# A change to a kernel

A Trainium2 kernel in Tile. Each change is traced through the code before it is run; then its result is given, and at the end why.

## The inputs

From the reference program:

~~~python
D_MODEL = 1024
BATCH = 1
SEQ = 512
DEPTH = 1
D_SC = 512
SC_KERNEL = 3
D_POOL = 512
POOL_WINDOWS = (2, 4, 8, 16)
N_POOL_GROUPS = 4
POOL_GROUP = D_POOL // N_POOL_GROUPS
POOL_OUT_GROUP = D_MODEL // N_POOL_GROUPS
D_CONF = 512
CONF_KERNEL = 31
N_DIFF_HEADS = 4
DIFF_HEAD_DIM = 64
D_DIFF_QK = N_DIFF_HEADS * 2 * DIFF_HEAD_DIM
D_DIFF_V = N_DIFF_HEADS * 2 * DIFF_HEAD_DIM
Q_BLOCK = 128
N_BRANCHES = 4
N_IN = 3 * D_SC + D_POOL + 2 * D_CONF + 2 * D_DIFF_QK + D_DIFF_V + N_BRANCHES * D_MODEL
D_FF = 2816
FFN_KERNEL = 3
EPS = 1e-6
kernel_name = "hybrid_parallel_gated_mixers"
_first_inputs = setup_inputs
_narrow_inputs = setup_inputs
~~~

The reference program's inputs, by name, type and shape:

~~~text
x: float32 [1, 512, 1024]
mix_norm: float32 [1, 1024]
w_in: float32 [1, 1024, 8704]
sc_conv: float32 [1, 3, 512]
sc_out: float32 [1, 512, 1024]
pool_w: float32 [1, 4, 128, 256]
pool_scale: float32 [1, 1024]
conf_conv: float32 [1, 31, 512]
conf_conv_b: float32 [1, 512]
conf_ln_g: float32 [1, 512]
conf_ln_b: float32 [1, 512]
conf_out: float32 [1, 512, 1024]
q_norm: float32 [1, 64]
k_norm: float32 [1, 64]
lambda_q1: float32 [1, 64]
lambda_k1: float32 [1, 64]
lambda_q2: float32 [1, 64]
lambda_k2: float32 [1, 64]
diff_subln: float32 [1, 128]
diff_out: float32 [1, 512, 1024]
w_o: float32 [1, 1024, 1024]
ffn_norm: float32 [1, 1024]
ffn_up: float32 [1, 1024, 5632]
ffn_conv: float32 [1, 3, 5632]
ffn_down: float32 [1, 2816, 1024]
~~~

## The kernel

This version passes the check below.

~~~python
import math
from contextlib import ExitStack
import concourse.bass as bass
import concourse.tile as tile
from concourse import mybir
from concourse._compat import with_exitstack
from concourse.masks import make_identity
F32 = mybir.dt.float32
F32R = mybir.dt.float32r
AF = mybir.ActivationFunctionType
ALU = mybir.AluOpType
AX = mybir.AxisListType
P = 128
T = 512
D = 1024
KD = D // P
HEADS = 4
HD = 64
DFF = 2816
NP = DFF // P
WINDOWS = (2, 4, 8, 16)
CK = 31
EPS = 1e-6
LAM_INIT = 0.8 - 0.6 * math.exp(0.0)
CW = 1024
TW = T + 16
GW = T + CK - 1
MID = 35
LEAD = 96
TAIL = 120
UPC = CW // P
AHEAD = 2
STEP = 13
TAP0 = 32
TAP1 = 560
VLAG = 8
OLAG = 8
WARM = 8
START = 2
PIECES = 4
PLAG = 8
NLAG = 11
ALAG = 6
HP = 0
RLAG = 6
QLAG = 24
MANUAL = []
LAG = 20
NEG = -1.0e30
COLS = {}
_n = 0
for _name, _w in (
    ("mix_norm", 8), ("ffn_norm", 8), ("sc_conv", 12), ("conf_conv", 4 * CK), ("conf_b", 4),
    ("ln_g", 4), ("ln_b", 4), ("pool_scale", 8), ("q_norm", 1), ("k_norm", 1), ("subln", 1),
    ("lam", 4 * HD), ("ffn_conv", 3 * 2 * NP),
):
    COLS[_name] = _n
    _n += _w
NCOLS = _n
NG = 16
@with_exitstack
def hybrid_layer_kernel(ctx: ExitStack, tc: tile.TileContext, xT: bass.AP, w: bass.AP, cols: bass.AP, out: bass.AP):
    nc = tc.nc
    const = ctx.enter_context(tc.tile_pool(name="const", bufs=1))
    big = ctx.enter_context(tc.tile_pool(name="big", bufs=1))
    wp = ctx.enter_context(tc.tile_pool(name="wp", bufs=3))
    mid = ctx.enter_context(tc.tile_pool(name="mid", bufs=MID))
    tmp = ctx.enter_context(tc.tile_pool(name="tmp", bufs=10))
    wide = ctx.enter_context(tc.tile_pool(name="wide", bufs=4))
    sm = ctx.enter_context(tc.tile_pool(name="sm", bufs=4))
    psum = ctx.enter_context(tc.tile_pool(name="psum", bufs=8, space=bass.MemoryType.PSUM))
    def bank(name):
        return psum.tile([P, T], F32, tag="bank", name=name)
    def t2(name, dt=F32):
        return tmp.tile([P, TW], dt, tag="tmp", name=name)[:, :T]
    def m2(name, dt=F32R):
        return mid.tile([P, T], dt, tag="mid", name=name)
    def padded(name, n, pool=tmp, tag="tmp", width=TW):
        t = pool.tile([P, width], F32, tag=tag, name=name)
        nc.gpsimd.memset(t[:, :n], 0.0)
        return t
    chunks = []
    n_chunks = w.shape[0]
    early = []
    def fetch(c, pieces=1):
        raw = wp.tile([P, CW], F32, tag="raw", name=f"wr{c}", bufs=2)
        for i in range(pieces):
            s = slice(i * CW // pieces, (i + 1) * CW // pieces)
            nc.sync.dma_start(raw[:, s], w[c][:, s])
        return raw
    def load_chunk(pieces=1):
        c = len(chunks)
        raw = early.pop(0) if early else fetch(c)
        hi = wp.tile([P, CW], F32R, tag="whi", name=f"wh{c}", bufs=3)
        lo = wp.tile([P, CW], F32R, tag="wlo", name=f"wl{c}", bufs=3)
        with tc.high_priority(HP):
            for i in range(pieces):
                s = slice(i * CW // pieces, (i + 1) * CW // pieces)
                nc.scalar.copy(hi[:, s], raw[:, s])
                nc.vector.tensor_tensor(out=lo[:, s], in0=raw[:, s], in1=hi[:, s].bitcast(F32), op=ALU.subtract)
        chunks.append((hi, lo))
    events = []
    state = {"unit": 0}
    def at(u, f):
        events.append((u, len(events), f))
        events.sort(key=lambda e: e[:2])
    def after(d, f):
        at(state["unit"] + d, f)
    def unit(width=1):
        u = state["unit"]
        state["unit"] += width
        while events and events[0][0] <= u:
            events.pop(0)[2]()
        c, o = divmod(u, UPC)
        while len(chunks) <= min(c + AHEAD, n_chunks - 1):
            load_chunk()
        s = slice(o * P, (o + width) * P)
        return chunks[c][0][:, s], chunks[c][1][:, s]
    def mm3(ps, a, b, start, stop):
        nc.tensor.matmul(ps, a[0], b[0], start=start, stop=False)
        nc.tensor.matmul(ps, a[0], b[1], start=False, stop=False)
        nc.tensor.matmul(ps, a[1], b[0], start=False, stop=stop)
    def project(ps, act):
        n = len(act)
        for k in range(n):
            mm3(ps, unit(), act[k], k == 0, k == n - 1)
    def project_pair(names, act):
        n = len(act)
        pss = [bank(x) for x in names]
        ws = [[] for _ in names]
        for i, ps in enumerate(pss):
            for k in range(n):
                ws[i].append(unit())
                if k < n - 1:
                    mm3(ps, ws[i][k], act[k], k == 0, False)
        for i, ps in enumerate(pss):
            mm3(ps, ws[i][n - 1], act[n - 1], n == 1, True)
        return pss
    def split(src, name, scale=None, dst=None):
        hi, lo = dst or (m2(name + "h"), m2(name + "l"))
        if scale is None:
            nc.scalar.copy(hi, src)
            nc.vector.tensor_tensor(out=lo, in0=src, in1=hi.bitcast(F32), op=ALU.subtract)
        else:
            nc.scalar.activation(hi, src, AF.Copy, scale=scale)
            nc.vector.scalar_tensor_tensor(
                out=lo, in0=src, scalar=scale, in1=hi.bitcast(F32), op0=ALU.mult, op1=ALU.subtract)
        return hi, lo
    def tsplit(src, name):
        return split(src, name, dst=(t2(name + "h", F32R), t2(name + "l", F32R)))
    gains = const.tile([P, LEAD], F32, name="gains")[:, :NG]
    ones32 = const.tile([P, P], F32, name="ones32")
    ones = const.tile([P, P], F32R, name="ones")
    ident = const.tile([P, P], F32, name="ident")
    total = const.tile([P, T], F32, name="total")
    mask = const.tile([P, T], F32, name="mask")
    rs = const.tile([P, T], F32, name="rs")
    colt = const.tile([P, NCOLS - NG], F32, name="colt")
    def col(name, i=0, n=1):
        o = COLS[name] + i
        return gains[:, o:o + n] if o < NG else colt[:, o - NG:o - NG + n]
    nc.gpsimd.memset(ones32, 1.0)
    nc.scalar.copy(ones, ones32)
    xin = [big.tile([P, 4, T], F32, tag=f"od{i}", name=f"xin{i}") for i in range(2)]
    hs = big.tile([P, KD, 2, T], F32R, name="hs")
    at_ = [big.tile([P, 4, T], F32R, name=f"at{i}") for i in range(2)]
    xt = [xin[k // 4][:, k % 4, :] for k in range(KD)]
    raw = []
    def raw_in(k):
        raw.append(split(xt[k], f"raw{k}", scale=col("mix_norm", k)))
    nc.sync.dma_start(xt[0], xT[0])
    nc.sync.dma_start(gains, cols[:, :NG])
    early.append(fetch(0, 2))
    nc.sync.dma_start(xt[1], xT[1])
    early.append(fetch(1))
    nc.sync.dma_start(xin[0][:, 2:4, :], xT[2:4].rearrange("k p t -> p k t"))
    nc.sync.dma_start(xin[1], xT[4:8].rearrange("k p t -> p k t"))
    zeros = t2("zeros", F32R)
    nc.vector.memset(zeros.bitcast(F32), 0.0)
    warm = psum.tile([P, T], F32, tag="bank", name="warm")
    for i in range(WARM):
        nc.tensor.matmul(warm, zeros[:, :P], zeros, start=True, stop=True)
    def add_square(total, src, first, name, eng=None):
        q = total if first else t2(name)
        nc.scalar.activation(q, src, AF.Square)
        if not first:
            (eng or nc.vector).tensor_tensor(out=total, in0=total, in1=q, op=ALU.add)
    with tc.manual_schedule(engines={mybir.EngineType.Activation, mybir.EngineType.DVE}):
        raw_in(0)
        load_chunk(PIECES)
        raw_in(1)
        load_chunk(2)
        for k in range(2):
            add_square(total, xt[k], k == 0, f"sq{k}", nc.gpsimd)
    nc.sync.dma_start(colt, cols[:, NG:])
    if MANUAL:
        ctx.enter_context(tc.manual_schedule(engines={getattr(mybir.EngineType, e) for e in MANUAL}))
    epsc = const.tile([P, 1], F32, name="epsc")
    nc.gpsimd.memset(epsc, EPS)
    make_identity(nc, ident)
    nc.gpsimd.memset(mask, 0.0)
    nc.gpsimd.affine_select(
        out=mask[:, T - P:], in_=mask[:, T - P:], pattern=[[-1, P]], base=0, channel_multiplier=1,
        compare_op=ALU.is_ge, fill=NEG)
    inv = const.tile([P, 16], F32, name="inv")
    for i in range(15):
        nc.gpsimd.memset(inv[:, i:i + 1], 1.0 / (i + 1))
    half = const.tile([P, 32 + TAIL], F32, name="half")[:, :32]
    nc.gpsimd.memset(half, -0.5)
    def rsqrt(ps, scale, dst, name):
        v = t2(name + "v")
        nc.scalar.activation(v, ps, AF.Identity, scale=scale, bias=epsc)
        s = t2(name + "s")
        nc.scalar.activation(s, v, AF.Ln)
        nc.scalar.activation(dst, s, AF.Exp, scale=-0.5)
        nc.vector.tensor_tensor(out=s, in0=dst, in1=dst, op=ALU.mult)
        nc.vector.scalar_tensor_tensor(out=s, in0=s, scalar=-0.5, in1=v, op0=ALU.mult, op1=ALU.mult)
        nc.vector.scalar_tensor_tensor(out=dst, in0=s, scalar=1.5, in1=dst, op0=ALU.add, op1=ALU.mult)
        return dst
    def rsqrt_small(sums, scale, n, name):
        v = sm.tile([P, 32], F32, tag="rv", name=f"{name}v")
        nc.vector.tensor_scalar(out=v[:, :n], in0=sums, scalar1=scale, scalar2=EPS, op0=ALU.mult, op1=ALU.add)
        r = sm.tile([P, 32], F32, tag="rr", name=f"{name}r")
        nc.gpsimd.tensor_tensor(out=r[:, :n], in0=v[:, :n], in1=half[:, :n], op=ALU.pow)
        return r
    def colsum(total, name):
        a = tsplit(total, name)
        ps = bank(name)
        nc.tensor.matmul(ps, ones, a[0], start=True, stop=False)
        nc.tensor.matmul(ps, ones, a[1], start=False, stop=True)
        return ps
    rsT = const.tile([P, 4], F32, name="rsT")
    rs2T = const.tile([P, 4], F32, name="rs2T")
    glus = [padded(f"glu{j}", CK - 1, wide, "wide", GW) for j in range(4)]
    def conf_glu(j, pa, pg):
        g = t2(f"g{j}")
        nc.vector.tensor_tensor(out=g, in0=pg, in1=rs, op=ALU.mult)
        nc.scalar.activation(g, g, AF.Sigmoid)
        nc.vector.tensor_tensor(out=g, in0=g, in1=rs, op=ALU.mult)
        nc.vector.tensor_tensor(out=glus[j][:, CK - 1:], in0=pa, in1=g, op=ALU.mult)
    first = [bank(f"ca{i}") for i in range(4)]
    def input_norm():
        ps = bank("ss1")
        for t in range(4):
            nc.tensor.matmul(ps[:, t:t + 1], total[:, t * P:(t + 1) * P], ones32[:, :1], start=True, stop=True)
        r = rsqrt_small(ps[:, :4], 1.0 / D, 4, "r1")
        nc.vector.tensor_copy(rsT, r[:, :4])
        nc.vector.scalar_tensor_tensor(
            out=rs2T, in0=rsT, scalar=1.0 / HD, in1=rsT, op0=ALU.mult, op1=ALU.mult)
        after(RLAG, spread_norm)
    def spread_norm():
        pb = bank("rsb")
        for t in range(4):
            nc.tensor.matmul(
                pb[:, t * P:(t + 1) * P], rsT[:, t:t + 1].broadcast_to([P, P]), ident, start=True, stop=True)
        nc.scalar.copy(rs, pb)
        conf_glu(0, *first[:2])
        conf_glu(1, *first[2:])
    for k in range(KD):
        if k >= 2:
            raw_in(k)
            add_square(total, xt[k], k == 0, f"sq{k}", nc.gpsimd)
        for ps in first:
            mm3(ps, unit(), raw[k], k == 0, k == KD - 1)
    input_norm()
    h = []
    def norm(k):
        t = t2(f"hn{k}")
        nc.vector.scalar_tensor_tensor(
            out=t, in0=xt[k], scalar=col("mix_norm", k), in1=rs, op0=ALU.mult, op1=ALU.mult)
        h.append(split(t, f"h{k}", dst=(hs[:, k, 0, :], hs[:, k, 1, :])))
    for j in range(2, 4):
        pa, pg = bank(f"pa{j}"), bank(f"pg{j}")
        project(pa, raw)
        project(pg, raw)
        conf_glu(j, pa, pg)
    for k in range(KD):
        after(NLAG * k, lambda k=k: norm(k))
    acc31 = [None] * 4
    def tap(j, i):
        wc = col("conf_conv", j * CK + i)
        if i == 0:
            acc31[j] = m2(f"cacc{j}", F32)
            nc.vector.tensor_scalar(
                out=acc31[j], in0=glus[j][:, :T], scalar1=wc, scalar2=col("conf_b", j), op0=ALU.mult, op1=ALU.add)
        else:
            nc.vector.scalar_tensor_tensor(
                out=acc31[j], in0=glus[j][:, i:i + T], scalar=wc, in1=acc31[j], op0=ALU.mult, op1=ALU.add)
    def time_major(name):
        pss = [bank(f"{name}{t}") for t in range(4)]
        for k in range(KD):
            wk = unit(4)
            for t in range(4):
                a = (raw[k][0][:, t * P:(t + 1) * P], raw[k][1][:, t * P:(t + 1) * P])
                mm3(pss[t], a, wk, k == 0, k == KD - 1)
        return pss
    def grouped(a):
        return a.rearrange("p (g d) -> p g d", d=HD)
    def qk_norm(name, pss):
        rows = []
        for t in range(4):
            q = t2(f"{name}q{t}")
            nc.scalar.activation(q, pss[t], AF.Square)
            sums = sm.tile([P, 8], F32, tag="sums", name=f"{name}ss{t}")
            nc.vector.tensor_reduce(out=sums, in_=grouped(q), op=ALU.add, axis=AX.X)
            nc.vector.tensor_scalar(
                out=sums, in0=sums, scalar1=rs2T[:, t:t + 1], scalar2=EPS, op0=ALU.mult, op1=ALU.add)
            nc.gpsimd.tensor_tensor(out=sums, in0=sums, in1=half[:, :8], op=ALU.pow)
            rows.append(sums)
        def apply(t):
            n = m2(f"{name}n{t}", F32)
            nc.vector.scalar_tensor_tensor(
                out=grouped(n), in0=grouped(pss[t]), scalar=rsT[:, t:t + 1],
                in1=rows[t].unsqueeze(2).broadcast_to([P, 8, HD]), op0=ALU.mult, op1=ALU.mult)
            rows[t] = n
        for t in range(4):
            after(ALAG + 2 * t, lambda t=t: apply(t))
        return rows
    def qk_heads(name, rows, gain):
        heads = []
        for i in range(HEADS):
            pt = bank(f"{name}T{i}")
            for t in range(4):
                nc.tensor.transpose(pt[:, t * P:(t + 1) * P], rows[t][:, i * P:(i + 1) * P], ident)
            heads.append(split(pt, f"{name}h{i}", scale=gain))
        return heads
    qg = const.tile([P, 1], F32, name="qg")
    nc.vector.tensor_scalar(out=qg, in0=col("q_norm"), scalar1=HD ** -0.5, scalar2=None, op0=ALU.mult)
    og = const.tile([P, 1], F32, name="og")
    nc.vector.tensor_scalar(out=og, in0=col("subln"), scalar1=1.0 - LAM_INIT, scalar2=None, op0=ALU.mult)
    lamt = t2("lamt")[:, :2 * HD].rearrange("p (a d) -> p a d", d=HD)
    lv = col("lam", 0, 4 * HD).rearrange("p (a d) -> p a d", d=HD)
    for i in range(2):
        nc.vector.tensor_tensor(out=lamt[:, i, :], in0=lv[:, 2 * i, :], in1=lv[:, 2 * i + 1, :], op=ALU.mult)
    lam2 = sm.tile([P, 2], F32, tag="lam2", name="lam2")
    nc.vector.tensor_reduce(out=lam2, in_=lamt, op=ALU.add, axis=AX.X)
    lam = const.tile([P, 1], F32, name="lamc")
    taps = [(j, i) for j in range(4) for i in range(CK)]
    u1, u2 = state["unit"] + TAP0, state["unit"] + TAP1
    for n, (j, i) in enumerate(taps):
        at(u1 + (u2 - u1) * n // len(taps), lambda j=j, i=i: tap(j, i))
    qrows = qk_norm("q", time_major("q"))
    qT, kT = [], []
    after(QLAG, lambda: qT.extend(qk_heads("q", qrows, qg)))
    krows = qk_norm("k", time_major("k"))
    after(QLAG, lambda: kT.extend(qk_heads("k", krows, col("k_norm"))))
    vps = time_major("v")
    od = [big.tile([P, HEADS, T], F32R, tag=f"od{i}", name=f"od{i}") for i in range(2)]
    v = [split(vps[t], f"v{t}", scale=rsT[:, t:t + 1]) for t in range(4)]
    nc.scalar.activation(lam2, lam2, AF.Exp)
    nc.vector.tensor_tensor(out=lam, in0=lam2[:, 0:1], in1=lam2[:, 1:2], op=ALU.subtract)
    nc.vector.tensor_scalar(out=lam, in0=lam, scalar1=LAM_INIT, scalar2=None, op0=ALU.add)
    def scores(i, hd):
        n = (i + 1) * P
        qs = slice(i * P, n)
        sc = [bank(f"sc{i}{hd}{m}") for m in range(2)]
        for a, b, s0, s1 in ((0, 0, True, False), (0, 1, False, False), (1, 0, False, True)):
            for m in range(2):
                r = slice(m * HD, (m + 1) * HD)
                nc.tensor.matmul(sc[m][:, :n], qT[hd][a][r, qs], kT[hd][b][r, :n], start=s0, stop=s1)
        st = sm.tile([P, 4], F32, tag="st", name=f"st{i}{hd}")
        ps = []
        for m in range(2):
            p = t2(f"p{i}{hd}{m}")
            nc.vector.tensor_tensor_reduce(
                out=p[:, :n], in0=sc[m][:, :n], in1=mask[:, T - n:], scale=-1.0, scalar=-NEG, op0=ALU.add, op1=ALU.min,
                accum_out=st[:, m:m + 1])
            nc.scalar.activation(
                p[:, :n], p[:, :n], AF.Exp, bias=st[:, m:m + 1], scale=-1.0, accum_out=st[:, 2 + m:3 + m])
            ps.append(p)
        nc.vector.reciprocal(st[:, 2:4], st[:, 2:4])
        nc.vector.tensor_tensor(out=st[:, 3:4], in0=st[:, 3:4], in1=lam, op=ALU.mult)
        nc.scalar.activation(ps[1][:, :n], ps[1][:, :n], AF.Copy, scale=st[:, 3:4])
        nc.vector.scalar_tensor_tensor(
            out=ps[0][:, :n], in0=ps[0][:, :n], scalar=st[:, 2:3], in1=ps[1][:, :n],
            op0=ALU.mult, op1=ALU.subtract)
        after(LAG, lambda: values(i, hd, ps[0]))
    def values(i, hd, a):
        n = (i + 1) * P
        pt = bank(f"aT{i}{hd}")
        for j in range(i + 1):
            js = slice(j * P, (j + 1) * P)
            nc.tensor.transpose(pt[:, js], a[:, js], ident)
        split(pt[:, :n].rearrange("p (j q) -> p j q", q=P), "",
              dst=tuple(x[:, :i + 1, i * P:n] for x in at_))
        if i == 3:
            after(VLAG, lambda: weighted(hd))
    def weighted(hd):
        po = bank(f"o{hd}")
        vs = slice(hd * P, (hd + 1) * P)
        for j in range(4):
            q = slice(j * P, T)
            mm3(po[:, q], (v[j][0][:, vs], v[j][1][:, vs]), (at_[0][:, j, q], at_[1][:, j, q]), j == 0, j == 3)
        q = t2(f"oq{hd}")
        nc.scalar.activation(q, po, AF.Square)
        a = tsplit(q, f"oq{hd}")
        after(OLAG, lambda: head_out(hd, po, a))
    def head_out(hd, po, a):
        ps = bank(f"os{hd}")
        nc.tensor.matmul(ps, ones, a[0], start=True, stop=False)
        nc.tensor.matmul(ps, ones, a[1], start=False, stop=True)
        r = rsqrt(ps, 1.0 / P, t2(f"or{hd}"), f"or{hd}")
        nc.vector.scalar_tensor_tensor(out=r, in0=po, scalar=og, in1=r, op0=ALU.mult, op1=ALU.mult)
        split(r, "", dst=(od[0][:, hd, :], od[1][:, hd, :]))
    u0 = state["unit"] + START
    for n in range(16):
        at(u0 + STEP * n, lambda n=n: scores(n % 4, n // 4))
    ysc = []
    def sc_in(j):
        pc = bank(f"c{j}")
        project(pc, h)
        c = t2(f"cs{j}")
        nc.scalar.copy(c, pc)
        px = bank(f"x{j}")
        project(px, h)
        u = padded(f"u{j}", 2)
        nc.vector.tensor_tensor(out=u[:, 2:2 + T], in0=px, in1=c, op=ALU.mult)
        nc.scalar.activation(c, u[:, 2:2 + T], AF.Copy, scale=col("sc_conv", j * 3 + 2))
        for i in (1, 0):
            nc.vector.scalar_tensor_tensor(
                out=c, in0=u[:, i:i + T], scalar=col("sc_conv", j * 3 + i), in1=c, op0=ALU.mult, op1=ALU.add)
        pb = bank(f"b{j}")
        project(pb, h)
        nc.vector.tensor_tensor(out=c, in0=pb, in1=c, op=ALU.mult)
        ysc.append(split(c, f"ysc{j}"))
    ypool = []
    def pool_in(g):
        win = WINDOWS[g]
        pp = bank(f"pi{g}")
        project(pp, h)
        x = padded(f"px{g}", 16)
        nc.scalar.copy(x[:, 16:16 + T], pp)
        cur, w2 = x, 1
        while w2 < win:
            nxt = tmp.tile([P, TW], F32, tag="tmp", name=f"ps{g}_{w2}")
            lo = 2 * w2 - 1
            nc.gpsimd.tensor_tensor(
                out=nxt[:, lo:16 + T], in0=cur[:, lo:16 + T], in1=cur[:, lo - w2:16 + T - w2], op=ALU.add)
            cur, w2 = nxt, 2 * w2
        after(PLAG, lambda: pool_out(g, win, x, cur))
    def pool_out(g, win, x, cur):
        o = t2(f"po{g}")
        nc.vector.scalar_tensor_tensor(
            out=o, in0=cur[:, 16:16 + T], scalar=1.0 / win, in1=x[:, 16:16 + T], op0=ALU.mult, op1=ALU.subtract)
        n = win - 1
        e = sm.tile([P, 16], F32, tag="edge", name=f"pe{g}")
        nc.vector.tensor_tensor(out=e[:, :n], in0=cur[:, 16:16 + n], in1=inv[:, :n], op=ALU.mult)
        nc.vector.tensor_tensor(out=o[:, :n], in0=e[:, :n], in1=x[:, 16:16 + n], op=ALU.subtract)
        ypool.append(split(o, f"yp{g}"))
    for j in range(4):
        sc_in(j)
    for g in range(4):
        pool_in(g)
    acc = [None] * KD
    merged = []
    def gate(m, name, keep=False):
        pg = bank(f"gt{name}{m}")
        project(pg, h)
        g = m2(f"sg{name}{m}", F32) if keep else t2(f"sg{name}{m}")
        nc.scalar.activation(g, pg, AF.Sigmoid)
        return g
    def merge(m, py, g, scale=None, first=False, last=False):
        o = m2(f"acc{m}", F32) if first else g
        if scale is None:
            nc.vector.tensor_tensor(out=o, in0=py, in1=g, op=ALU.mult)
        else:
            nc.vector.scalar_tensor_tensor(out=o, in0=py, scalar=scale, in1=g, op0=ALU.mult, op1=ALU.mult)
        if first:
            acc[m] = o
        else:
            nc.vector.tensor_tensor(out=acc[m], in0=acc[m], in1=o, op=ALU.add)
        if last:
            merged.append(split(acc[m], f"mg{m}"))
    def mixed(m, name, act):
        py = bank(f"y{name}{m}")
        project(py, act)
        return py
    for m in range(KD):
        py = mixed(m, "s", ysc)
        merge(m, py, gate(m, "s"), first=True)
    for m in range(KD):
        py = mixed(m, "p", [ypool[m // 2]])
        merge(m, py, gate(m, "p"), scale=col("pool_scale", m))
    ydiff = [(od[0][:, i, :], od[1][:, i, :]) for i in range(HEADS)]
    for m in range(KD):
        py = mixed(m, "d", ydiff)
        merge(m, py, gate(m, "d"))
    yconf = []
    gates = []
    def norm_mean():
        t = t2("cm")
        nc.vector.tensor_tensor(out=t, in0=acc31[0], in1=acc31[1], op=ALU.add)
        for j in (2, 3):
            nc.vector.tensor_tensor(out=t, in0=t, in1=acc31[j], op=ALU.add)
        mu = colsum(t, "mu")
        for j in range(4):
            nc.vector.scalar_tensor_tensor(
                out=acc31[j], in0=mu, scalar=-1.0 / 512, in1=acc31[j], op0=ALU.mult, op1=ALU.add)
            add_square(total, acc31[j], j == 0, f"cv{j}")
    def norm_out():
        rl = rsqrt(colsum(total, "var"), 1.0 / 512, t2("rl"), "rl")
        for j in range(4):
            a = acc31[j]
            nc.vector.tensor_tensor(out=a, in0=a, in1=rl, op=ALU.mult)
            nc.scalar.activation(a, a, AF.Silu, scale=col("ln_g", j), bias=col("ln_b", j))
            yconf.append(split(a, f"yc{j}"))
    for m in range(KD):
        if m == 2:
            while events:
                events.pop(0)[2]()
            norm_mean()
        if m == 4:
            norm_out()
        gates.append(gate(m, "c", True))
    for m in range(KD):
        merge(m, mixed(m, "c", yconf), gates[m], last=True)
    x1 = []
    for m in range(KD):
        x1.append(wide.tile([P, GW], F32, tag="wide", name=f"x1{m}")[:, :T] if m < 4 else m2(f"x1{m}", F32))
        nc.sync.dma_start(x1[m], xT[m])
    x2 = []
    def wo_out(m, ps):
        nc.vector.tensor_tensor(out=x1[m], in0=ps, in1=x1[m], op=ALU.add)
        x2.append(split(x1[m], f"x2{m}", scale=col("ffn_norm", m), dst=(hs[:, m, 0, :], hs[:, m, 1, :])))
        add_square(total, x1[m], m == 0, f"sr{m}")
    pss = project_pair(["wo0", "wo1"], merged)
    for m in range(2):
        wo_out(m, pss[m])
    for m in range(2, KD):
        ps = bank(f"wo{m}")
        project(ps, merged)
        wo_out(m, ps)
    acts = []
    def ffn_conv(ps, p, half):
        u = padded(f"f{p}{half}", 2)
        nc.vector.tensor_tensor(out=u[:, 2:2 + T], in0=ps, in1=rs, op=ALU.mult)
        c = t2(f"fc{p}{half}")
        o = (half * NP + p) * 3
        nc.scalar.activation(c, u[:, 2:2 + T], AF.Copy, scale=col("ffn_conv", o + 2))
        for i in (1, 0):
            nc.vector.scalar_tensor_tensor(
                out=c, in0=u[:, i:i + T], scalar=col("ffn_conv", o + i), in1=c, op0=ALU.mult, op1=ALU.add)
        return c
    for p in range(NP):
        if p == 0:
            pss = project_pair(["fg0", "fu0"], x2)
            rsqrt(colsum(total, "ss2"), 1.0 / D, rs, "r2")
        else:
            pss = [bank(f"fg{p}"), bank(f"fu{p}")]
            for ps in pss:
                project(ps, x2)
        g = ffn_conv(pss[0], p, 0)
        nc.scalar.activation(g, g, AF.Silu)
        u = ffn_conv(pss[1], p, 1)
        nc.vector.tensor_tensor(out=g, in0=g, in1=u, op=ALU.mult)
        home = od if p < 4 else at_ if p < 8 else None
        dst = home and (home[0][:, p % 4, :], home[1][:, p % 4, :])
        acts.append(split(g, f"a{p}", dst=dst))
    for m in range(KD):
        ps = bank(f"dn{m}")
        project(ps, acts)
        o = t2(f"out{m}")
        for c in (slice(0, T),) if m < KD - 1 else (slice(0, T // 2), slice(T // 2, T)):
            nc.vector.tensor_tensor(out=o[:, c], in0=ps[:, c], in1=x1[m][:, c], op=ALU.add)
            nc.sync.dma_start(out[m][:, c], o[:, c])
def _layout(x, mix_norm, w_in, sc_conv, sc_out, pool_w, pool_scale, conf_conv, conf_conv_b, conf_ln_g, conf_ln_b,
            conf_out, q_norm, k_norm, lambda_q1, lambda_k1, lambda_q2, lambda_k2, diff_subln, diff_out, w_o,
            ffn_norm, ffn_up, ffn_conv, ffn_down):
    import numpy as np
    f = np.float32
    xT = np.ascontiguousarray(np.asarray(x, f)[0].T.reshape(KD, P, T))
    def blocks(a):
        a = np.asarray(a, f)
        return a.reshape(a.shape[0] // P, P, a.shape[1] // P, P)
    w_in = np.asarray(w_in, f)[0]
    win = blocks(w_in)
    so, co, do, wo = (blocks(np.asarray(a, f)[0]) for a in (sc_out, conf_out, diff_out, w_o))
    up, dn = blocks(np.asarray(ffn_up, f)[0]), blocks(np.asarray(ffn_down, f)[0])
    pw = np.asarray(pool_w, f)[0]
    parts = []
    def tile_of(b, m):
        parts.extend(b[k, :, m, :] for k in range(b.shape[0]))
    for k in range(KD):
        parts.extend(win[k, :, m, :] for m in (16, 20, 17, 21))
    for j in range(2, 4):
        tile_of(win, 16 + j)
        tile_of(win, 20 + j)
    for c0 in (3072, 3584, 4096):
        parts.extend(w_in[k * P:(k + 1) * P, c0:c0 + 512] for k in range(KD))
    for j in range(4):
        for base in (4, 8, 0):
            tile_of(win, base + j)
    for g in range(4):
        tile_of(win, 12 + g)
    for br, outs in ((0, so), (1, None), (3, do), (2, None)):
        for m in range(KD):
            if br == 2:
                tile_of(win, 36 + br * 8 + m)
                continue
            if outs is None:
                parts.append(pw[m // 2][:, (m % 2) * P:(m % 2 + 1) * P])
            else:
                tile_of(outs, m)
            tile_of(win, 36 + br * 8 + m)
    for m in range(KD):
        tile_of(co, m)
    for m in range(KD):
        tile_of(wo, m)
    for p in range(NP):
        tile_of(up, p)
        tile_of(up, NP + p)
    for m in range(KD):
        tile_of(dn, m)
    stream = np.concatenate(parts, axis=1)
    w = np.ascontiguousarray(stream.reshape(P, -1, CW).transpose(1, 0, 2))
    def chan(v):
        v = np.asarray(v, f)
        return v.reshape(-1, P).T
    def taps(c):
        c = np.asarray(c, f)[0]
        return c.reshape(c.shape[0], -1, P).transpose(2, 1, 0).reshape(P, -1)
    def twice(v):
        v = np.asarray(v, f)[0]
        return np.concatenate([v, v])[:, None]
    lam = np.concatenate([np.asarray(a, f)[0] for a in (lambda_q1, lambda_k1, lambda_q2, lambda_k2)])
    cols = np.concatenate([
        chan(mix_norm), chan(ffn_norm), taps(sc_conv), taps(conf_conv), chan(conf_conv_b), chan(conf_ln_g),
        chan(conf_ln_b), chan(pool_scale), twice(q_norm), twice(k_norm), chan(diff_subln),
        np.broadcast_to(lam, (P, lam.size)), taps(ffn_conv)], axis=1)
    return {"xT": xT, "w": w, "cols": np.ascontiguousarray(cols)}
def kernel(**inputs):
    import numpy as np
    import concourse.bacc as bacc
    from concourse.bass_utils import run_bass_kernel_spmd
    arrays = _layout(**inputs)
    nc = bacc.Bacc("TRN2", target_bir_lowering=False, num_devices=1)
    args = [
        nc.dram_tensor(n, a.shape, mybir.dt.from_np(a.dtype), kind="ExternalInput").ap() for n, a in arrays.items()]
    args.append(nc.dram_tensor("outT", (KD, P, T), F32, kind="ExternalOutput").ap())
    with tile.TileContext(nc) as tc:
        hybrid_layer_kernel(tc, *args)
    r = run_bass_kernel_spmd(nc, [arrays], core_ids=[0])
    o = np.asarray(r.results[0]["outT"])
    return np.ascontiguousarray(o.reshape(D, T).T)[None]
~~~

## The check

Each version is built for the chip and then run in the instruction-level simulator with its race detector on. The run must end, and the outputs must be finite and agree with the reference within bounds. A version can fail by a data race, a semaphore race, a deadlock, NaN or inf, wrong values, a read of memory that it has not written, or a refusal by the build. The simulator fills memory that was never written with NaN and refuses most reads of bytes that still belong to an earlier tile. Tile gives a tile its slot at its first write; tiles of one tag take their slots in the order in which the code first writes them, while other ready work may be reordered; a deadlock over slots is found when the kernel is built.

## Change 1, to the kernel above

~~~diff
--- before.py
+++ after.py
@@ -42,6 +42,8 @@
 NLAG = 11
 ALAG = 6
 HP = 0
+SQ0 = 12
+SQS = 4
 RLAG = 6
 QLAG = 24
 MANUAL = []
@@ -190,8 +192,6 @@
         load_chunk(PIECES)
         raw_in(1)
         load_chunk(2)
-        for k in range(2):
-            add_square(total, xt[k], k == 0, f"sq{k}", nc.gpsimd)
     nc.sync.dma_start(colt, cols[:, NG:])
     if MANUAL:
         ctx.enter_context(tc.manual_schedule(engines={getattr(mybir.EngineType, e) for e in MANUAL}))
@@ -257,12 +257,13 @@
         conf_glu(0, *first[:2])
         conf_glu(1, *first[2:])
     for k in range(KD):
+        at(SQ0 + SQS * k, lambda k=k: add_square(total, xt[k], k == 0, f"sq{k}"))
+    at(SQ0 + SQS * KD, input_norm)
+    for k in range(KD):
         if k >= 2:
             raw_in(k)
-            add_square(total, xt[k], k == 0, f"sq{k}", nc.gpsimd)
         for ps in first:
             mm3(ps, unit(), raw[k], k == 0, k == KD - 1)
-    input_norm()
     h = []
     def norm(k):
         t = t2(f"hn{k}")
@@ -350,14 +351,21 @@
     nc.scalar.activation(lam2, lam2, AF.Exp)
     nc.vector.tensor_tensor(out=lam, in0=lam2[:, 0:1], in1=lam2[:, 1:2], op=ALU.subtract)
     nc.vector.tensor_scalar(out=lam, in0=lam, scalar1=LAM_INIT, scalar2=None, op0=ALU.add)
-    def scores(i, hd):
+    def scores(*pair):
+        banks = [[bank(f"sc{i}{hd}{m}") for m in range(2)] for i, hd in pair]
+        for (i, hd), sc in zip(pair, banks):
+            score_matmuls(i, hd, sc)
+        for (i, hd), sc in zip(pair, banks):
+            softmax(i, hd, sc)
+    def score_matmuls(i, hd, sc):
         n = (i + 1) * P
         qs = slice(i * P, n)
-        sc = [bank(f"sc{i}{hd}{m}") for m in range(2)]
         for a, b, s0, s1 in ((0, 0, True, False), (0, 1, False, False), (1, 0, False, True)):
             for m in range(2):
                 r = slice(m * HD, (m + 1) * HD)
                 nc.tensor.matmul(sc[m][:, :n], qT[hd][a][r, qs], kT[hd][b][r, :n], start=s0, stop=s1)
+    def softmax(i, hd, sc):
+        n = (i + 1) * P
         st = sm.tile([P, 4], F32, tag="st", name=f"st{i}{hd}")
         ps = []
         for m in range(2):
@@ -403,8 +411,8 @@
         nc.vector.scalar_tensor_tensor(out=r, in0=po, scalar=og, in1=r, op0=ALU.mult, op1=ALU.mult)
         split(r, "", dst=(od[0][:, hd, :], od[1][:, hd, :]))
     u0 = state["unit"] + START
-    for n in range(16):
-        at(u0 + STEP * n, lambda n=n: scores(n % 4, n // 4))
+    for n in range(8):
+        at(u0 + 2 * STEP * n, lambda n=n: scores((2 * n % 4, n // 2), (2 * n % 4 + 1, n // 2)))
     ysc = []
     def sc_in(j):
         pc = bank(f"c{j}")
~~~

### Trace

1. The diff, hunk by hunk.
 - Constants: adds `SQ0 = 12` and `SQS = 4`. No buffer.
 - Prologue: removes the two `add_square` calls for k = 0 and 1 from the `manual_schedule` block. Touches `total`, `xt[0..1]` and tag `tmp`.
 - Main first loop: all eight `add_square` calls become events at units 12, 16, ..., 40, on the default engine VectorE. `input_norm` becomes an event at unit 44, and the direct call after the loop is removed. Touches `total`, `rsT`, `rs2T`, banks `ss1` and `rsb`, and `rs`.
 - `scores`: split into `score_matmuls` and `softmax`, run on pairs. Touches four `sc` banks, `st` (bufs 4) and `p` in tag `tmp`.
 - Scheduling of scores: eight events 26 units apart replace sixteen events 13 apart.

2. Constants. Each name is used only in `at(SQ0 + SQS * k, ...)` and `at(SQ0 + SQS * KD, input_norm)`. The values are 12 + 4k and 12 + 32 = 44. Both are defined at module level before use.

3. Squares. The first write to `total` now comes from k = 0 (`q = total if first`), fired inside `unit()` when u = 12. Is anything reading `total` before that? The only early reader is `input_norm`, through `total[:, t * P:(t + 1) * P]`, and it is queued at 44. The squares sit at 12, 16, 20, 24, 28, 32, 36 and 40, so all eight are traced before 44. The lambda binds `k=k`, so each event keeps its own index. The add is `nc.vector.tensor_tensor` on SBUF fp32 operands, which VectorE may do. `xt[k]` comes from DMAs traced before the loop. The `total` chain is complete when read.

4. Who waits for `input_norm`'s results? The chain is `input_norm` -> `after(RLAG, spread_norm)` -> `nc.scalar.copy(rs, pb)`. That copy is the first write of `rs`: `rs = const.tile([P, T], F32, name="rs")` only declares it, and no memset covers it. The readers of `rs` are `conf_glu` (twice per call), `norm`, and later `ffn_conv`.

5. Unit at which `rs` is written, after the change. `unit()` does `u = state["unit"]`, then `state["unit"] += width`, then pops events with `events[0][0] <= u`. At u = 44 the state is already 45 when `input_norm` runs, so `after(RLAG, ...)` queues `spread_norm` at 45 + 6 = 51.

6. Units of the readers. The first loop takes 8 x 4 units, 0 to 31, through `mm3(ps, unit(), ...)`. Then `for j in range(2, 4)` runs. For j = 2, `project(pa, raw)` has `len(act)` = 8 and takes units 32 to 39. `project(pg, raw)` takes 40 to 47. Then comes `conf_glu(j, pa, pg)` directly, not as an event. For j = 3 the units are 48 to 55 and 56 to 63.

7. Is `conf_glu(2, ...)` traced before the write of `rs`? At that point the last unit taken is 47. The event queue still holds `spread_norm` at 51, which fires only in the j = 3 `project(pa, raw)` at u = 51. So `nc.vector.tensor_tensor(out=g, in0=pg, in1=rs, op=ALU.mult)` for j = 2 is recorded four units earlier than `nc.scalar.copy(rs, pb)`.

8. Does an earlier event write `rs`? Events up to 47 are the eight squares and `input_norm`. `input_norm` writes `ps`, `r`, `rsT` and `rs2T`, never `rs`. `norm` events are queued only after the j loop. The other writer, `rsqrt(colsum(total, "ss2"), 1.0 / D, rs, "r2")`, is in the FFN. Nothing closes the suspicion.

9. The former order, as a check on the count. `input_norm()` ran after unit 31 with state 32, so `spread_norm` fired at 38, inside `project(pa, raw)` for j = 2, before `conf_glu(2)`. The move from 38 to 51 carries it past the reader at 47/48.

10. Could the scheduler repair the order? Dependencies are taken in traced order: for j = 2 the read precedes the write, so at most the write is made to wait for the read. No read-after-write edge can exist, since at the read no write of `rs` has been recorded. The read has no producer on any schedule. `rs` is in pool `const`, and at that read its bytes hold nothing this kernel wrote as `rs`.

11. What follows from it. `g` for j = 2 would be `pg * rs` with unwritten `rs`; if a run continued, that content would reach `glus[2]` and, through the taps, the conformer branch. The refusal or detection belongs to the read itself, ahead of any NaN in an output.

12. Remaining: banks around the shift. At unit 48 the tiles are `ca0..3`, `pa2`, `pg2`, `ss1`, `pa3`, which is eight. `ss1` frees after `rsqrt_small` reads it, and `pa2` and `pg2` free after `conf_glu(2)`, so `rsb` at 51 finds a slot. No cycle arises there.

13. Remaining: the pairs. `2 * n % 4` is (2n) % 4: n = 0 gives (0,0),(1,0); n = 1 gives (2,0),(3,0); n = 7 gives (2,3),(3,3). All sixteen (i, hd) pairs appear once. Each pair takes four banks, written by matmuls before either softmax reads. `st` uses two of four slots, and `p` four of ten, two of which are held for `LAG` = 20 units, less than the spacing of 26. In the i = 3 pair, `values(2)` is queued before `values(3)`, so `at_` is filled before `weighted`, 8 units later. In each matmul group, `start` comes only on the first of three into a separate bank, and the Trainium skill states that the `first_mm` flag clears only the bank and quadrants written. No fault shows in this hunk.

14. Forecast: the score pairing and the delayed squares hold, but delaying `input_norm` to unit 44 puts the first write of `rs` at unit 51, after `conf_glu(2)` has read it once unit 47 is done. This is certain on every schedule and is met first, as a read of memory that was never written. The NaN reading of the same fault ranks second, as its consequence.

Verdict before the run: it reads memory that it has not written, or goes out of bounds (chance of passing: 3 in 100).

### Result

The version read memory that it had not written, or went out of bounds.

~~~text
RuntimeError: Attempt to read data for sbuf tensor rs_85 (id: 12) accessed memory that's uninitialized
~~~

## Trying a fix

Steps 5 to 7 found this fault: `rs_85` in the message is the `rs` tile. `input_norm` at unit 44 queues `spread_norm` at 51, after `conf_glu(2)` has read `rs`. A repair must put that write by unit 47; a spacing `SQS` of 3 suffices.

~~~diff
--- before.py
+++ after.py
@@ -44,5 +44,5 @@
 HP = 0
 SQ0 = 12
-SQS = 4
+SQS = 3
 RLAG = 6
 QLAG = 24
~~~

Squares fall at units 12 to 33 and `input_norm` at 36, so `spread_norm` is queued at 37 + 6 = 43 and writes `rs` before `conf_glu(2)` is traced after unit 47. At 43 the banks are `ca0..3`, `pa2`, `ss1`, `pg2` and `rsb`: eight. The remaining risk is in the paired scores, which the first fault kept from running; their slot counts in `psum` and `tmp` appear to fit. Chance of passing: 90 in 100.

The patched version passed the check.

The pass confirms that `SQS = 3` lets `rs` be written before its first read; the patched version was not run on a chip. This cures the fault by placing the write first. It gives up part of the delay: square k runs k units earlier, `input_norm` eight. "A repair must put that write by unit 47" is too strong: making `conf_glu(2, ...)` an event after `spread_norm` would also order them. No hunk was tested alone.

## Why change 1 failed

The rule comes from the code, and the run bears it out: a read traced before any write of its tile has no producer, and declaring `rs` writes nothing. Before the change, the direct `input_norm()` call straight after the first loop protected the reader. A chip would be harmed too, since leftover SBUF bytes would reach `glus[2]` and the conformer branch (not run).

The trace in hindsight. Steps 5 to 7 decided it, and the recount agrees, as does 38 in step 9. Two lists are incomplete. Step 3, "The only early reader is `input_norm`": `add_square` for k = 1 to 7 also reads `total` through `in0=total`, after k = 0 has written it. Step 4, "The readers of `rs` are `conf_glu` (twice per call), `norm`, and later `ffn_conv`": `rsqrt`, given `rs` as `dst`, reads it too, after writing it. Neither touches the finding. The trace named no second fault. The patched version keeps the paired scores and the delayed squares, and its pass bears out, for the simulator, the finding of step 13 that the pairing brings no fault. There `rsb` is written at unit 43, before `pa3`, so the order of banks in step 12 was not itself run.

To carry over. When a direct call becomes an event at a unit number, add its own delay and any delay it queues, counting that `state["unit"]` has already advanced, and check that the first write is traced before every reader: compare its unit with the last unit before a directly called reader, and with the unit of a queued one.
